# A change to a kernel

A Trainium2 kernel in Tile. Each change is traced through the code before it is run; then its result is given, and at the end why.

## The inputs

From the reference program:

~~~python
D_MODEL = 1024
BATCH = 1
SEQ = 512
DEPTH = 1
HEAD_DIM_A = 64
WIDTH_A = D_MODEL // 2
N_HEADS_A = WIDTH_A // HEAD_DIM_A
HEAD_DIM_B = 64
WIDTH_B = D_MODEL // 2
N_HEADS_B = WIDTH_B // HEAD_DIM_B
CONV_K = 5
CHUNK = 64
N_DIR = 2
N_GROUPS = 4
EXPERTS_PER_GROUP = 8
N_EXPERTS = N_GROUPS * EXPERTS_PER_GROUP
TOP_K = 2
D_EXPERT = D_MODEL // 4
N_MOD = 6
EPS = 1e-6
NEG_INF = -1e30
SPLIT_WIDTHS = (3 * WIDTH_A, WIDTH_A, 2 * N_DIR * N_HEADS_A,
                2 * WIDTH_B, WIDTH_B, WIDTH_B, 2 * N_DIR * N_HEADS_B, 2 * D_MODEL)
D_IN = sum(SPLIT_WIDTHS)
SPLIT_POINTS = tuple(sum(SPLIT_WIDTHS[: i + 1]) for i in range(len(SPLIT_WIDTHS) - 1))
kernel_name = "hybrid_gdn_mlstm_hiermoe_adaln"
~~~

The reference program's inputs, by name, type and shape:

~~~text
x: float32 [1, 512, 1024]
c: float32 [1, 1024]
ada_w: float32 [1, 1024, 6144]
ada_b: float32 [1, 6144]
norm_mix_g: float32 [1, 1024]
norm_ffn_g: float32 [1, 1024]
w_in: float32 [1, 1024, 6208]
gdn_conv_w: float32 [1, 5, 1536]
gdn_a_log: float32 [1, 2, 8]
gdn_dt_bias: float32 [1, 2, 8]
gdn_norm_g: float32 [1, 64]
mlstm_conv_w: float32 [1, 5, 1024]
mlstm_i_bias: float32 [1, 2, 8]
mlstm_f_bias: float32 [1, 2, 8]
mlstm_norm_g: float32 [1, 512]
w_branch_a: float32 [1, 512, 1024]
w_branch_b: float32 [1, 512, 1024]
w_out: float32 [1, 1024, 1024]
router_group: float32 [1, 1024, 4]
router_expert: float32 [1, 1024, 32]
w_gate: float32 [1, 32, 1024, 256]
w_up: float32 [1, 32, 1024, 256]
w_down: float32 [1, 32, 256, 1024]
final_norm_g: float32 [1024]
~~~

## The kernel

This version passes the check below. Parts that the changes do not touch are left out, as marked.

~~~python
from contextlib import ExitStack
from itertools import chain, islice
import concourse.bass as bass
import concourse.tile as tile
from concourse import mybir
F32 = mybir.dt.float32
F32R = mybir.dt.float32r
I32 = mybir.dt.int32
AF = mybir.ActivationFunctionType
OP = mybir.AluOpType
AX = mybir.AxisListType
PSUM = bass.MemoryType.PSUM
D, S, H, HD = 1024, 512, 8, 64
KD = D // 128
NT = S // 128
NCH = S // 64
NE, FE = 32, 256
# ... lines 18 to 63 left out
    same = (i // 64) == (j // 64)
# ... lines 65 to 87 left out
def bcast_rows(ap_tensor, offset, n, parts=128):
    return bass.AP(tensor=ap_tensor, offset=offset, ap=[[0, parts], [1, n]])
def hybrid_kernel(tc, ins, out, consts_in):
    nc = tc.nc
    ctx = ExitStack()
    with ctx:
        _body(tc, nc, ctx, ins, out, consts_in)
def _body(tc, nc, ctx, ins, out, consts_in):
    V, A, G, PE, DMA = nc.vector, nc.scalar, nc.gpsimd, nc.tensor, nc.sync
    x, w_in, ada_w = ins["x"][0], ins["w_in"][0], ins["ada_w"][0]
    pc = ctx.enter_context(tc.tile_pool(name="consts", bufs=1, side="left"))
# ... lines 99 to 105 left out
    def ps(tag, shape=None):
        uid[0] += 1
        n, b = psum["tags"][tag]
        return psum["pool"].tile([128, n], F32, name=f"ps_{tag}{uid[0]}", tag=tag, bufs=b)
# ... lines 110 to 114 left out
    def move(key, dst, src, scale=None, default="a", choices="av"):
# ... lines 116 to 130 left out
    ident = pc.tile([128, 128], F32, name="ident")
    DMA.dma_start(ident, consts_in[:, 0:128])
    cst = sm.tile([128, len(KEPT) - 1, 128], F32, name="cst")
    C = {k: cst[:, i, :] for i, k in enumerate(KEPT[1:])}
# ... lines 135 to 142 left out
    half = pc.tile([128, 16], F32, name="half")
    V.memset(half, -0.5)
    def rsqrt_small(dst, src, n):
        return G.tensor_tensor(dst, src, half[:src.shape[0], :n], op=OP.pow)
# ... lines 147 to 154 left out
    V.tensor_scalar(cT, cT, 0.5, None, op0=OP.mult)
# ... lines 156 to 164 left out
    ppr = pr.enter_context(tc.tile_pool(name="proj", bufs=1, side="right"))
# ... lines 166 to 171 left out
    s1 = st1.enter_context(tc.tile_pool(name="gtmp", bufs=1, side="right"))
# ... lines 173 to 175 left out
    p0 = st0.enter_context(tc.tile_pool(name="start", bufs=1, side="left"))
# ... lines 177 to 179 left out
    RAWP = nb("wraw", 2, 3)
    def load_w(src, n, name, first=False):
        raw = ppr.tile([128, KD, 128], F32, name=name + "_raw", tag="wraw", bufs=RAWP)
# ... lines 183 to 192 left out
    EARLY = [512, 0, 640, 128]
    early = {}
    def early_w(i):
        if i == 0:
            early[i] = load_w([(w_in[:, 2048:2080], 0, 32), (w_in[:, 4128:4160], 32, 32)], 64, "wg"), 64
        else:
            c0 = EARLY[i - 1]
            early[i] = load_w([(w_in[:, c0:c0 + 128], 0, 128)], 128, f"w{c0}", i > 1), 128
    adaw = {}
    def ada_load(q):
        adaw[q] = p0.tile([128, KD, 2, 256], F32, name=f"adaw{q}", tag="adaw", bufs=3)
        for b in range(2):
            c0 = b * D + q * 256
# ... lines 206 to 217 left out
    ss = p0.tile([128, NT], F32, name="ss")
# ... lines 219 to 238 left out
    in_order = ctx.enter_context(ExitStack())
    in_order.enter_context(tc.manual_schedule(engines={mybir.EngineType.PE}))
# ... lines 241 to 268 left out
    for nm, n in (("gdn_conv_w", 12), ("mlstm_conv_w", 8)):
# ... lines 270 to 282 left out
        if c0 in EARLY:
# ... lines 284 to 300 left out
    for i, nm in enumerate(("gdn_dt_bias", "mlstm_f_bias", "mlstm_i_bias", "gdn_a_log")):
# ... lines 302 to 315 left out
    V.tensor_scalar(bet, bet, 0.5, 0.5, op0=OP.mult, op1=OP.add)
# ... lines 317 to 319 left out
    A.activation(az, az, AF.Exp, scale=-1.0)
    ea = s1.tile([128, 16], F32, name="ea")
    A.activation(ea, bias[:, 3], AF.Exp)
    A.activation(az, az, AF.Ln, bias=1.0)
    V.scalar_tensor_tensor(zf, zf, 0.0, az, op0=OP.max, op1=OP.add)
# ... lines 325 to 361 left out
    tmp = s1.tile([128, NT, 2, 16], F32, name="yrow")
# ... lines 363 to 389 left out
    def mlstm_scalars():
        st1 = ctx.enter_context(ExitStack())
        s1 = st1.enter_context(tc.tile_pool(name="mtmp", bufs=1, side="left"))
# ... lines 393 to 395 left out
        V.tensor_tensor(aa, ii, yb, op=OP.subtract)
# ... lines 397 to 461 left out
        for _ in range(n):
# ... lines 463 to 469 left out
        A.activation(th, p, AF.Tanh, scale=0.5)
# ... lines 471 to 493 left out
        A.activation(th, ac, AF.Tanh, scale=0.5)
        sh = (lambda a: a.rearrange("p (n c) -> p n c", n=NCH)) if len(dst.shape) == 3 else (lambda a: a)
        V.scalar_tensor_tensor(dst, sh(th), 1.0, sh(ac), op0=OP.add, op1=OP.mult)
# ... lines 497 to 504 left out
    def to_scan(src, d, hp, swap):
        for hh in range(2):
            r0 = (1 - hh if swap else hh) * 64
# ... lines 508 to 526 left out
    def gdn_pair(hp):
# ... lines 528 to 533 left out
        for j, col0 in ((0, 512), (1, 0)):
            p = proj_tile(col0 + hp * 128)
            nm = f"{j}_{hp}"
# ... lines 537 to 548 left out
        A.activation(nrm, nrm, AF.Exp, scale=-0.5)
# ... lines 550 to 581 left out
    def gdn_value(hp):
        p = proj_tile(1024 + hp * 128)
        nm = f"v{hp}"
# ... lines 585 to 598 left out
        for _ in g_:
# ... lines 600 to 646 left out
    mdr = dram("mdr", [4, D])
# ... lines 648 to 655 left out
    def mod_chunk(q):
        i, c0 = q // 4, (q % 4) * 256
# ... lines 658 to 663 left out
        for h in range(2):
# ... lines 665 to 667 left out
            for k in range(4):
                kk = h * 4 + k
# ... lines 670 to 697 left out
    pb = stB.enter_context(tc.tile_pool(name="mlstm", bufs=1, side="right"))
# ... lines 699 to 701 left out
    def mlstm_pair(hp):
# ... lines 703 to 713 left out
        A.activation(to, p, AF.Tanh, scale=0.5)
# ... lines 715 to 746 left out
        tot = pb.tile([128, 2, 2, NT, 65], F32, name=f"tot{hp}", tag="tot", bufs=nb("tot", 1, 2))
# ... lines 748 to 806 left out
        hv = hb.rearrange("p t h c -> p h t c")
# ... lines 808 to 825 left out
        V.scalar_tensor_tensor(to, to, 1.0, p, op0=OP.add, op1=OP.mult)
# ... lines 827 to 903 left out
    def scan():
        px_ = stC.enter_context(tc.tile_pool(name="scan", bufs=1, side="left"))
        z = None
        for s in range(NCH):
# ... lines 908 to 915 left out
            for hh in range(2):
                s_ = halves[hh]
                for d in range(2):
                    both(f"zv{s}{hh}{d}", z[s_, hh, d], vp[s_, :, ch[d]],
                         bes[s_, s, d].unsqueeze(2).to_broadcast([64, 4, 64]), OP.mult, "g")
# ... lines 921 to 927 left out
            if s < NCH - 1:
                vs = px_.tile([128, 2, 4, 64], F32, name=f"vs{s}", tag="vs", bufs=nb("vs", 1, 2))
                V.tensor_tensor(vs, pv, eks[:, s].unsqueeze(3).to_broadcast([128, 2, 4, 64]), op=OP.mult)
# ... lines 931 to 933 left out
            if s < NCH - 1:
                p = ps("c")
                pu = p.rearrange("p (d a j) -> p d a j", d=2, a=4)
                for d in range(2):
                    for hp in range(4):
                        for hh in range(2):
                            PE.matmul(pu[halves[1 - hh], d, hp], kst[halves[hh], hp, ch[d]], vs[halves[hh], d, hp],
                                      start=True, stop=True)
                nz = px_.tile([128, 2, 2, 4, 64], F32, name=f"z{s + 1}", tag="z", bufs=2)
                for hh in range(2):
                    s_ = halves[1 - hh]
                    if s:
                        both(f"nz{s}{hh}", nz[s_, hh], z[s_, hh], egw[s_, s].unsqueeze(3).to_broadcast([64, 2, 4, 64]),
                             OP.mult, "g")
                        V.tensor_tensor(nz[s_, hh], nz[s_, hh], pu[s_], op=OP.add)
                    else:
                        move(f"nz{s}{hh}", nz[s_, hh], pu[s_])
# ... lines 951 to 968 left out
    for i in range(2):
        DMA.dma_start(grw[0:4, i * 64:i * 64 + 64], bass.AP(tensor=ins["gdn_norm_g"].tensor,
                      offset=ins["gdn_norm_g"].offset, ap=[[0, 4], [1, 64]]))
    DMA.dma_start(grw[4:8], ins["mlstm_norm_g"].rearrange("a (k p) -> (a k) p", p=128))
    p = ps("m")
    PE.transpose(p[:, :8], grw, C["ident"][:8, :8])
    V.tensor_scalar(gcol, p[:, :8], 0.5, None, op0=OP.mult)
    def branch_operand(i, src):
        move(f"bh{i}", brT[i // 4][0][:, i % 4], src, gcol[:, i:i + 1])
        V.scalar_tensor_tensor(brT[i // 4][1][:, i % 4], src, gcol[:, i:i + 1], brT[i // 4][0][:, i % 4].bitcast(F32),
                               op0=OP.mult, op1=OP.subtract)
    def branch_out(w, i0, j2, fin):
        raw = ppr.tile([128, 4, 256], F32, name=f"br{i0}_{j2}_raw", tag="wraw", bufs=RAWP)
        hi = ppr.tile([128, 4, 256], F32R, name=f"br{i0}_{j2}_hi", tag="whi", bufs=nb("whi", 2, 3))
        lo = ppr.tile([128, 4, 256], F32R, name=f"br{i0}_{j2}_lo", tag="wlo", bufs=nb("wlo", 2, 3))
        DMA.dma_start(raw, w[:, j2 * 256:j2 * 256 + 256].rearrange("(k p) n -> p k n", p=128))
        move(f"bwh{i0}{j2}", hi, raw, choices="avg")
        both(f"bwl{i0}{j2}", lo, raw, hi.bitcast(F32), OP.subtract, "g")
        x0, x1 = brT[i0 // 4]
        for jj in range(2):
            c = slice(jj * 128, jj * 128 + 128)
# ... lines 990 to 994 left out
            fin(j2 * 2 + jj, p)
# ... lines 996 to 999 left out
    def first_branch():
        for hp in range(4):
# ... lines 1002 to 1004 left out
            if eng(f"s2{hp}", "a", "avg") == "a":
                A.activation(s2, o, AF.Square)
# ... lines 1007 to 1009 left out
            V.tensor_reduce(r, s2, axis=AX.X, op=OP.add)
            V.tensor_scalar(r, r, 1.0 / 64, EPS, op0=OP.mult, op1=OP.add)
            rsqrt_small(r, r, NCH)
            both(f"on{hp}", o, o, r.unsqueeze(2).to_broadcast([128, NCH, 64]), OP.mult)
# ... lines 1014 to 1033 left out
    def second_branch():
        def merge(j, p):
# ... lines 1036 to 1039 left out
            both(f"yl{j}", yT[1][:, j], mg, yT[0][:, j].bitcast(F32), OP.subtract)
# ... lines 1041 to 1046 left out
    for c, n in (("p", 5), ("s", 8), ("g", 20), ("m", 28), ("d", 16)):
        for _ in range(n - ORDER_B.count(c) - ORDER_C.count(c) - (ORDER_A.count(c) if c == "g" else 0)):
            take(todo[c], 1)
    stC.close()
    stG.close()
    pE = ctx.enter_context(tc.tile_pool(name="post", bufs=1, side="left"))
    hh = [pE.tile([128, 2, D], F32, name=f"h1{j}", tag="h1", bufs=2) for j in range(2)]
    h1 = [hh[t // 2][:, t % 2] for t in range(NT)]
    low = ctx.enter_context(tc.tile_pool(name="low", bufs=1, side="left"))
    LOW = {"la": 2}
    LOWQ = ("la", "la", "lb", "lc")
    stY = ctx.enter_context(ExitStack())
    pya = stY.enter_context(tc.tile_pool(name="yacc", bufs=1, side="left"))
    yacc = [h1[j // 2][:, j % 2 * S:j % 2 * S + S] for j in range(KD)]
    stBr = ctx.enter_context(ExitStack())
# ... lines 1062 to 1066 left out
    for c in "mgfd":
        while take(todo[c], 1):
            pass
    stBr.close()
    mod_rows()
    stB.close()
    stM.close()
    pY = stY.enter_context(tc.tile_pool(name="ytile", bufs=1, side="left"))
    yT = [pY.tile([128, KD, S], F32R, name=f"yT{i}") for i in range(2)]
    modb = pY.tile([128, D], F32, name="modb")
    DMA.dma_start(modb, bass.AP(tensor=mdr.tensor, offset=mdr.offset + 2 * D, ap=[[0, 128], [1, D]]))
    pO = stY.enter_context(tc.tile_pool(name="outw", bufs=1, side="left"))
    def load_out():
        raws = []
        for q in range(4):
            raw = low.tile([128, 2, 512], F32, name=f"wor{q}", tag=LOWQ[q], bufs=LOW.get(LOWQ[q], 1))
            DMA.dma_start(raw, ins["w_out"][0][q * 256:q * 256 + 256, 0:512]
                          .rearrange("(k p) n -> p k n", p=128))
            raws.append(raw)
        return raws
    def out_weights(raws):
        w = []
        for q, raw in enumerate(raws):
            hi = pO.tile([128, 2, 512], F32R, name=f"woh{q}", tag="woh", bufs=4)
            lo = pO.tile([128, 2, 512], F32R, name=f"wol{q}", tag="wol", bufs=4)
            move(f"woh{q}", hi, raw, choices="avg")
            both(f"wol{q}", lo, raw, hi.bitcast(F32), OP.subtract, "g")
            w.append((hi, lo))
        return w
    for _ in chain(operands(), second_branch()):
        pass
    wo = [out_weights(load_out())]
    for t in range(NT):
        DMA.dma_start(h1[t], x[t * 128:t * 128 + 128])
# ... lines 1101 to 1107 stand in the diff
    stW = ctx.enter_context(ExitStack())
    pw = stW.enter_context(tc.tile_pool(name="expw", bufs=1, side="right"))
    RAW = 9
    EXTRA = 4
    def weight_tile(nm):
        return pw.tile([128, 2048], F32, name="wr" + nm, tag="wraw", bufs=RAW)
    def load_part(r, e, c):
        if c == 2:
            DMA.dma_start(r.rearrange("p (e k n) -> p e k n", e=1, k=2), ins["w_down"][0, e].rearrange("e (k p) n -> p e k n", p=128))
        else:
            for b, nm in enumerate(("w_gate", "w_up")):
                DMA.dma_start(r[:, b * 1024:b * 1024 + 1024], ins[nm][0, e]
                              .rearrange("e (p k) n -> p (e k n)", p=128)[:, c * 1024:c * 1024 + 1024])
    WTS = {}
    h1d = dram("h1d", [S, D])
    order = []
    for e in range(NE + 1):
        order += ([(e, 0), (e, 1)] if e < NE else []) + [(e - 1, 2)] * (e > 0)
    PLACES = RAW + EXTRA + 3
    which = {}
    def slot(nm, i):
        j = i % PLACES
        if j < RAW:
            return weight_tile(nm)
        pool, tag, n = ((pwx, "wx", EXTRA) if j < RAW + EXTRA else (pE, "h1", 2) if j < PLACES - 1 else (pw3, "w3", 1))
        return pool.tile([128, 2048], F32, name="wr" + nm, tag=tag, bufs=n)
    def load_ahead(limit):
        while len(WTS) < min(limit, len(order)):
            i = len(WTS)
            e, c = order[i]
            WTS[e, c] = slot(f"{e}_{c}", i)
            if e >= FIXED and e not in which:
                which[e] = nc.values_load(eid[0:1, e:e + 1], engines=[mybir.EngineType.SP], min_val=0, max_val=NE - 1,
                                          skip_runtime_bounds_check_because="a permutation of the experts")
            load_part(WTS[e, c], slice(e, e + 1) if e < FIXED else bass.ds(which[e], 1), c)
    def kept(shape, name, dt=F32):
        return pk.tile(shape, dt, name=name)
    iot = kept([128, 256], "iot")
    G.iota(iot, pattern=[[1, 256]], base=0, channel_multiplier=0, allow_small_or_imprecise_dtypes=True)
    slots = kept([128, 8], "slots")
    zero = kept([128, 32], "zero")
    V.memset(zero, 0.0)
    acol = kept([128, 2, KD], "acol")
    DMA.dma_start(acol, mdr[0:2].rearrange("i (p k) -> p i k", p=128))
    ss = kept([128, NT], "ss2")
    e12 = kept([128, NT, 2, 4, 8], "e12")
    cnt = kept([128, NT, 32], "cnt")
    base = kept([128, NT, 32], "base")
    local = kept([128, NT, 32], "local")
    eid = kept([128, 32], "eid", I32)
    colsp = kept([128, 32, 2 * NT], "colsp", I32)
    G.memset(colsp[0:1], 0)
    cols = kept([128, 32, 2 * NT], "cols", I32)
# ... lines 1161 to 1166 left out
    cslot, oslot = (kept([128, 32], nm) for nm in ("cslot", "oslot"))
    stR = ctx.enter_context(ExitStack())
    prt = stR.enter_context(tc.tile_pool(name="route", bufs=1, side="right"))
    stT = ctx.enter_context(ExitStack())
    prl = stT.enter_context(tc.tile_pool(name="logits", bufs=1, side="right"))
    rw = prl.tile([128, KD, 36], F32, name="rw")
# ... lines 1173 to 1175 left out
    DMA.dma_start(mrows, mdr[0:2].rearrange("i (k p) -> (i k) p", p=128))
    more_consts(prt, ROUTE)()
    V.tensor_copy(slots, C["slots"][:, 0:8])
    wraw = []
    for q in range(2):
        r = weight_tile(f"o{q}").rearrange("p (k n) -> p k n", k=4)
# ... lines 1182 to 1185 left out
    PE.transpose(p[:, :16], mrows, C["ident"][:16, :16])
    mcol = prl.tile([128, 2, KD], F32, name="mcol")
    V.tensor_copy(mcol.rearrange("p i k -> p (i k)"), p[:, :16])
    rws = prl.tile([128, KD, 36], F32, name="rws")
    V.tensor_tensor(rws, rw, mcol[:, 1].unsqueeze(2).to_broadcast([128, KD, 36]), op=OP.mult)
    rwt = prl.tile([128, 36], F32, name="rwt")
    V.tensor_reduce(rwt, rws.rearrange("p k n -> p n k"), axis=AX.X, op=OP.add)
    V.tensor_tensor(rw, rw, mcol[:, 0].unsqueeze(2).to_broadcast([128, KD, 36]), op=OP.mult)
# ... lines 1194 to 1201 left out
    V.tensor_scalar(rev, iot[:, 0:32], -1.0, 64.0, op0=OP.mult, op1=OP.add)
    V.tensor_scalar(modb, modb, 0.5, None, op0=OP.mult)
    pcnt = ps("m")
    trir, onesr = (prt.tile([128, 128], F32R, name=nm) for nm in ("trir", "onesr"))
    A.activation(trir, C["tri128s1"], AF.Copy)
    A.activation(onesr, C["ones"], AF.Copy)
    gmx = prt.tile([128, NT], F32, name="gmx")
    def logits_in(t, c):
        hT = prl.tile([128, 4, 128], F32, name=f"hT{t}{c}", tag="hT", bufs=2)
        p = ps("c")
        for k in range(4):
            PE.transpose(p[:, k * 128:(k + 1) * 128], h1[t][:, (c * 4 + k) * 128:(c * 4 + k + 1) * 128], C["ident"])
        move(f"lh{t}{c}", hT.rearrange("p k c -> p (k c)"), p)
        sq = prl.tile([128, 512], F32, name=f"sq{t}{c}", tag="sq", bufs=1)
        A.activation(sq, h1[t][:, c * 512:c * 512 + 512], AF.Square, accum_out=s2[:, c, t:t + 1])
# ... lines 1217 to 1220 left out
    def norm_scale(t):
        sc = ss[:, t:t + 1]
        V.tensor_scalar(sc, s2[:, 1, t:t + 1], s2[:, 0, t:t + 1], 1.0 / D, op0=OP.add, op1=OP.mult)
        rsqrt_small(sc, sc, 1)
    def split_x(t, pool, tags, bufs):
        xv = h1[t].rearrange("q (p k) -> q k p", k=KD)
        hi, lo = (pool.tile([128, 1024], F32R, name=f"x{i}_{t}", tag=tags[i], bufs=bufs[i])
                  .rearrange("q (k p) -> q k p", k=KD) for i in range(2))
        if t < 2:
            full = prl.tile([128, 1024], F32, name=f"xf{t}").rearrange("q (k p) -> q k p", k=KD) if t == 0 else xf[0]
            xf.append(full)
            A.activation(full, xv, AF.Copy, scale=ss[:, t:t + 1])
            A.activation(hi, full, AF.Copy)
            G.tensor_tensor(lo, full, hi.bitcast(F32), op=OP.subtract)
        else:
            A.activation(hi, xv, AF.Copy, scale=ss[:, t:t + 1])
            yield
            V.scalar_tensor_tensor(lo, xv, ss[:, t:t + 1], hi.bitcast(F32), op0=OP.mult, op1=OP.subtract)
        xs[t] = hi, lo
        yield
    def choose(t):
        def small(shape, name, dt=F32):
            return prt.tile(shape, dt, name=f"{name}_{t}", tag=name, bufs=2)
        sc = ss[:, t:t + 1]
        V.scalar_tensor_tensor(lg[:, t], lg[:, t], sc, rc, op0=OP.mult, op1=OP.add)
        yield
        V.scalar_tensor_tensor(lg[:, t], pl[:, 144 + t * 36:180 + t * 36], sc, lg[:, t], op0=OP.mult, op1=OP.add)
        yield
        gl, el = lg[:, t, 0:4], lg[:, t, 4:36]
        gq, gi, q, at = small([128, 4], "gq"), small([128, 1], "gi"), small([128, 32], "q"), small([128, 1], "at")
        V.tensor_reduce(gmx[:, t:t + 1], gl, axis=AX.X, op=OP.max)
        yield
        V.scalar_tensor_tensor(gq, gl, gmx[:, t:t + 1], rev[:, 0:4], op0=OP.is_ge, op1=OP.mult)
        yield
        V.tensor_reduce(gi, gq, axis=AX.X, op=OP.max)
# ... lines 1256 to 1258 left out
        V.tensor_tensor(el.rearrange("p (g e) -> p g e", g=4), el.rearrange("p (g e) -> p g e", g=4),
                        gq.unsqueeze(2).to_broadcast([128, 4, 8]), op=OP.add)
        yield
        o = e12[:, t].rearrange("p i g e -> p i (g e)")
        for i in range(2):
            V.tensor_reduce(m12[:, t, i:i + 1], el, axis=AX.X, op=OP.max)
            yield
            V.scalar_tensor_tensor(q, el, m12[:, t, i:i + 1], rev, op0=OP.is_ge, op1=OP.mult)
            yield
            V.tensor_reduce(at, q, axis=AX.X, op=OP.max)
            yield
            V.tensor_scalar(o[:, i], rev, at, None, op0=OP.is_equal)
# ... lines 1271 to 1277 left out
        V.tensor_tensor_scan(es[t][:, 1], es[t][:, 0].bitcast(F32), zero, 0.0, op0=OP.add, op1=OP.add)
        yield
    def run(*gens):
        for g in gens:
            for _ in g:
                pass
    def weave(main, others, n=1):
        i = 0
        for _ in main:
# ... lines 1287 to 1289 left out
        for _ in others:
            pass
    def rank(t, es):
# ... lines 1293 to 1302 left out
        V.tensor_reduce(rowf, row, axis=AX.X, op=OP.add)
# ... lines 1304 to 1318 left out
        for _ in range(lead):
# ... lines 1320 to 1327 left out
    in_order = ctx.enter_context(ExitStack())
    in_order.enter_context(tc.manual_schedule(engines={mybir.EngineType.PE, mybir.EngineType.Activation,
                                                       mybir.EngineType.DVE, mybir.EngineType.Pool}))
    hT, es, ohs, xs, parts, xf = {}, {}, {}, {}, {}, []
    def out_split(q):
        raw = wraw[q]
# ... lines 1334 to 1377 left out
    xall = pm.tile([128, KD, 2 * S + SEG], F32, name="xall")
# ... lines 1379 to 1386 left out
    def dispatch(t, engines, ready=(), part=range(4)):
        for k2, engine in zip(part, engines):
            p = ready[k2] if k2 in ready else bank(t, k2)
            for k in range(2):
                kk = 2 * k2 + k
                po, xo = p[:, k * 256:k * 256 + 256], xall[:, kk, t * 256:t * 256 + 256]
                if engine == "v":
                    V.tensor_scalar(xo, po, acol[:, 0, kk:kk + 1], acol[:, 1, kk:kk + 1], op0=OP.mult, op1=OP.add)
                else:
                    A.activation(xo, po, AF.Identity, scale=acol[:, 0, kk:kk + 1], bias=acol[:, 1, kk:kk + 1])
                yield
    pwx = stX.enter_context(tc.tile_pool(name="expw2", bufs=1, side="left"))
    load_ahead(RAW + EXTRA)
    ready = {}
    pwd = None
    def route_dispatch():
        for t in range(NT):
            yield from dispatch(t, [eng(f"di{t}{k2}", dflt, "av") for k2, dflt in enumerate(("aaav", "aava", "vava", "vava")[t])],
                                ready if t == 0 else ())
    def route_input(t):
        yield from split_x(t, *((low, ("la", "lb"), (2, 1)) if t == NT - 1 else (pwd, ("dh", "dl"), (1, 1))))
# ... lines 1408 to 1411 left out
    def route_columns():
        for t in range(2, NT):
            yield from columns(t)
    def route_ranks():
        for t in range(2, NT):
            rank(t, es[t])
            yield
    def route_counts():
        pv = pcnt[:, 0:384].rearrange("p (t e) -> p t e", t=NT)
        V.tensor_copy(cnt, pv[:, :, 32:64])
        yield
        V.scalar_tensor_tensor(base, cnt, -1.0, pv[:, :, 64:96], op0=OP.mult, op1=OP.add)
        yield
        V.scalar_tensor_tensor(cols.rearrange("p e t -> p t e")[:, 0:NT], iot[:, 0:NT].unsqueeze(2).to_broadcast([128, NT, 32]), 256.0,
                               base, op0=OP.mult, op1=OP.add)
        yield
        for t in range(NT):
            V.tensor_tensor(off[:, t + 1], off[:, t], cnt[:, t], op=OP.add)
            yield
        V.tensor_scalar(cols.rearrange("p e t -> p t e")[:, NT:], off[:, 0:NT], float(CAP), None, op0=OP.min)
# ... lines 1432 to 1434 left out
    def route_groups():
        V.tensor_tensor(ge, lg[:, :, 0:4], gmx.unsqueeze(2).to_broadcast([128, NT, 4]), op=OP.subtract)
        yield
    def route_zero():
        G.memset(xall[:, :, 2 * S:], 0.0)
# ... lines 1440 to 1443 left out
    def route_logits_in():
        nonlocal pwd
        hT[1, NT - 1] = logits_in(NT - 1, 1)
        stT.close()
        pwd = stX.enter_context(tc.tile_pool(name="expd", bufs=1, side="left"))
# ... lines 1449 to 1452 left out
    steps = {"B": route_banks(), "L": route_logits_in(), "O": route_logits_out(), "s": route_scale(),
             "c": last2, "k": cx[0], "D": route_dispatch(), "X": route_input(NT - 2), "Y": route_input(NT - 1), "r": route_ranks(), "C": choose(NT - 1),
             "K": route_columns(), "T": route_counts(), "G": route_groups(), "Z": route_zero()}
    for ch in ROUTE_ORDER:
        next(steps[ch], None)
    run(*steps.values())
    stR.close()
    stP.close()
    psum["pool"] = ctx.enter_context(tc.tile_pool(name="psum2", bufs=1, space=PSUM))
# ... lines 1462 to 1464 left out
    px = stX.enter_context(tc.tile_pool(name="expx", bufs=1, side="left"))
    gt2 = px.tile([128, 768], F32, name="gt2")
    for i, (n, w) in enumerate(((64, 512), (64, 512), (32, 256), (32, 256), (32, 256), (32, 256))):
        r, c, o = ((i, 0, i * 512) if i < 2 else (i - 2, 512, (i - 2) * 256))
        DMA.dma_start(gt2[r * n:r * n + n, c:c + w], bass.AP(tensor=mdr.tensor, offset=mdr.offset + 3 * D + o, ap=[[0, n], [1, w]]))
    ybuf = dram("ybuf", [2 * S, D])
    skip = "the tables are built on the chip from counts that add up to 2*S"
    XW = CAP + SEG
    xin = [pool.tile([128, KD, XW], F32, name=f"xin{i}", tag=tag, bufs=1)
           for i, (pool, tag) in enumerate(((low, "lc"), (pwd, "dh"), (pwd, "dl"), (low, "lb")))]
    for x_ in xin:
        G.memset(x_, 0.0)
    def expert_in(cols, xg):
        vs = nc.values_load_multi_w_load_instructions(
            cols, engines=[mybir.EngineType.Activation], min_val=0, max_val=2 * S,
            skip_runtime_bounds_check_because=skip)[1]
        for t in range(NT):
            o = slice(t * SEG, t * SEG + SEG)
            if len(vs) > NT:
                o = bass.ds(nc.s_assert_within(vs[NT + t], 0, CAP, skip_runtime_bounds_check_because="the table is bounded by CAP")
                            if t else 0, SEG)
            A.activation(xg[:, :, o], xall[:, :, bass.ds(vs[t], SEG)], AF.Copy)
    def up(p, xg, w, wide):
        for n in (64, 32)[:1 + wide]:
            for kk in range(KD):
                r = w[kk // 4].rearrange("p (b k n) -> p b k n", b=2, k=4)[:, :, kk % 4]
                f = dict(start=(kk == 0), stop=(kk == KD - 1))
                if n == 64:
                    for b in range(2):
                        PE.matmul(p[64 * b:64 * b + 64, 0:256], xg[:, kk, 0:64], r[:, b], **f)
                else:
                    for g in range(4):
                        PE.matmul(p[32 * g:32 * g + 32, 256:384], xg[:, kk, 64:96], r[:, g // 2, g % 2 * 128:g % 2 * 128 + 128], **f)
    def activate(p, nm, wide):
        n = 384 if wide else 256
        act = px.tile([64, 384], F32, name="act" + nm, tag="act", bufs=1)[:, 0:n]
        A.activation(act, p[0:64, 0:n], AF.Tanh, scale=0.5)
# ... lines 1502 to 1504 left out
    def turn(act, nm, wide):
        p = ps("m")
        n = CAP if wide else NARROW
        pv = p[:, 0:2 * n].rearrange("p (j c) -> p j c", j=2)
        i64 = C["ident"][0:64, 0:64]
# ... lines 1510 to 1513 left out
        at = px.tile([128, 2, CAP], F32, name="at" + nm, tag="at", bufs=2)[:, :, 0:n]
        A.activation(at, pv, AF.Copy)
        return at
    def down(at, w, wide):
        p = ps("d")
        for j in range(2):
            for c in range(2):
                PE.matmul(p[64 * c:64 * c + 64, 0:512], at[:, j, 0:64], w[:, j * D + c * 512:j * D + c * 512 + 512],
                          start=(j == 0), stop=(j == 1))
        for j in range(2 if wide else 0):
            for c in range(4):
                PE.matmul(p[32 * c:32 * c + 32, 512:768], at[:, j, 64:96], w[:, j * D + c * 256:j * D + c * 256 + 256],
                          start=(j == 0), stop=(j == 1))
        return p
    def gated(p, nm, wide):
        n = 768 if wide else 512
        y = low.tile([128, D], F32, name="y" + nm, tag="la", bufs=2)[:, 0:n]
        V.tensor_tensor(y, p[:, 0:n], gt2[:, 0:n], op=OP.mult)
        return y
    def write(y, ix, parts=1):
        return G.indirect_dma_start(out=ybuf.rearrange("r (a n) -> (r a) n", a=parts), out_offset=bass.IndirectOffsetOnAxis(ap=ix, axis=0),
                                    in_=y, in_offset=None, bounds_check=parts * 2 * S - 1, oob_is_err=False).ins
    def t32(nm, n=32):
        return px.tile([128, n], F32, name=nm)
    jcol, pcol = slots[:, 4:5], slots[:, 5:6]
    tot = off[:, NT]
    big = px.tile([128, NT, 32], F32, name="big")
    first = t32("first")
    idx, idxp = (px.tile([128, 2, 32], I32, name=nm) for nm in ("idx", "idxp"))
    bend, bstart = t32("bend"), t32("bstart")
    nvi = px.tile([128, 1], I32, name="nvi")
    tmp, most, num2 = t32("tmp"), t32("most"), t32("num2", 2)
    def rows_of(idx, tot, first, s=slice(0, NE)):
        for i, (n, s0) in enumerate(((64, 0), (32, 64))):
            parts = 128 // n
            V.tensor_scalar(num2[:, 0:1], pcol, float(n), None, op0=OP.is_ge)
            for j in range(2, parts):
                V.scalar_tensor_tensor(num2[:, 0:1], pcol, float(n * j), num2[:, 0:1], op0=OP.is_ge, op1=OP.add)
            V.scalar_tensor_tensor(num2[:, 1:2], num2[:, 0:1], -float(n), pcol, op0=OP.mult, op1=OP.add)
            V.tensor_scalar(num2[:, 1:2], num2[:, 1:2], float(s0), None, op0=OP.add)
            V.tensor_scalar(tmp[:, s], tot[:, s], num2[:, 1:2], 16384.0, op0=OP.is_le, op1=OP.mult)
            V.tensor_tensor(tmp[:, s], tmp[:, s], first[:, s], op=OP.add)
            V.tensor_scalar(tmp[:, s], tmp[:, s], num2[:, 1:2], float(parts), op0=OP.add, op1=OP.mult)
# ... lines 1557 to 1563 stand in the diff
        V.scalar_tensor_tensor(over, tot, float(NARROW), over, op0=OP.is_gt, op1=OP.max)
        V.tensor_tensor_scan(bstart, over, zero, 0.0, op0=OP.add, op1=OP.add)
        V.scalar_tensor_tensor(tmp, iot[:, 0:32], bstart[:, 31:32], bstart, op0=OP.add, op1=OP.subtract)
        V.scalar_tensor_tensor(rank, bstart, -1.0, tmp, op0=OP.add, op1=OP.subtract)
        V.tensor_tensor(rank, rank, over, op=OP.mult)
        V.tensor_tensor(rank, rank, tmp, op=OP.add)
        V.tensor_tensor(perm, rank.unsqueeze(1).to_broadcast([128, NE - FIXED, 32]),
# ... lines 1571 to 1576 stand in the diff
        V.tensor_reduce(dst[rows, FIXED:], prod[rows], axis=AX.X, op=OP.add)
# ... lines 1578 to 1590 stand in the diff
    rowi = kept([128, NT, 2], "rowi", I32)
    def late_tables():
        for dst, src in ((cslot, cnt), (oslot, off[:, 0:NT])):
            V.tensor_tensor(big, src, slots[:, 0:NT].unsqueeze(2).to_broadcast([128, NT, 32]), op=OP.mult)
            yield
            V.tensor_reduce(dst, big.rearrange("p t e -> p e t"), axis=AX.X, op=OP.add)
            yield
        V.tensor_tensor(big, local, base, op=OP.subtract)
        yield
        V.tensor_tensor(big, big, off[:, 0:NT], op=OP.add)
        yield
        V.tensor_tensor(big, big, first.unsqueeze(1).to_broadcast([128, NT, 32]), op=OP.add)
        yield
        e2 = e12.rearrange("p t i g e -> p t i (g e)")
        for i in range(2):
            V.tensor_tensor(e2[:, :, i], e2[:, :, i], big, op=OP.mult)
            yield
        rowf = tmp[:, 0:NT * 2]
        V.tensor_reduce(rowf, e2.rearrange("p t i e -> p (t i) e"), axis=AX.X, op=OP.add)
        yield
        V.tensor_copy(rowi.rearrange("p t i -> p (t i)"), rowf)
        yield
        A.activation(ge, ge, AF.Exp)
        yield
        V.tensor_reduce(pgr, ge, axis=AX.X, op=OP.add)
        yield
        V.tensor_tensor(e21, m12[:, :, 1], m12[:, :, 0], op=OP.subtract)
        yield
        A.activation(e21, e21, AF.Exp)
        yield
        V.reciprocal(pgr, pgr)
        yield
        V.tensor_scalar(wv[:, 0], e21, 1.0, None, op0=OP.add)
        yield
        V.reciprocal(wv[:, 0], wv[:, 0])
        yield
        V.scalar_tensor_tensor(wv[:, 0], wv[:, 0], 0.5, pgr, op0=OP.mult, op1=OP.mult)
# ... lines 1628 to 1651 stand in the diff
        V.tensor_tensor(bstart, bend, bstart, op=OP.subtract)
        yield
        V.tensor_copy(nvi, bend[:, 31:32])
        yield
    at, py, wrote = {}, {}, []
# ... lines 1657 to 1666 stand in the diff
        y = gated(py.pop(l), f"{l}", wide)
        for i, c in enumerate((slice(0, 512), slice(512, 768))[:1 + wide]):
# ... lines 1669 to 1678 stand in the diff
            pu = ps("m")
            up(pu, xin[e % 4], [WTS[e, c] for c in range(2)], e < WIDE)
            done += 2
            load_ahead(PLACES + done)
# ... lines 1683 to 1689 stand in the diff
            done += 1
            load_ahead(PLACES + done)
            if b >= NE - 2:
                finish(b)
        if e < NE:
# ... lines 1695 to 1701 stand in the diff
    rr = [pw.tile([128, 2048], F32, name=f"rr{t}", tag="wraw", bufs=RAW).rearrange("p (i d) -> p i d", i=2) for t in range(NT)]
# ... lines 1703 to 1771 stand in the diff
                                 in_offset=bass.IndirectOffsetOnAxis(ap=rowi[:, t, i:i + 1], axis=0))
    s4 = t32("s4", 2)
    hv = [hb[t // 2][:, t % 2] for t in range(NT)]
    ctx.enter_context(tc.manual_schedule(engines={mybir.EngineType.Activation, mybir.EngineType.DVE,
                                                  mybir.EngineType.Pool}))
    def add(t, i, c=slice(0, D)):
        V.scalar_tensor_tensor(hv[t][:, c], rr[t][:, i, c], wv[:, i, t:t + 1], hv[t][:, c], op0=OP.mult, op1=OP.add)
    def scale(t):
        sc = ss[:, t:t + 1]
        V.tensor_scalar(sc, sc, 1.0 / D, EPS, op0=OP.mult, op1=OP.add)
# ... lines 1782 to 1806 stand in the diff
    rsqrt_small(sc, sc, 1)
    for c in cs:
        V.tensor_tensor(r1[:, c], hv[last][:, c], fg[:, c], op=OP.mult)
    V.tensor_scalar(r1[:, cs[0]], r1[:, cs[0]], sc, None, op0=OP.mult)
    A.activation(r0[:, cs[1]], r1[:, cs[1]], AF.Copy, scale=sc)
    store(last, r1[:, cs[0]], cs[0])
    store(last, r0[:, cs[1]], cs[1])
_INS = ["x", "c", "ada_w", "ada_b", "norm_mix_g", "norm_ffn_g", "w_in", "gdn_conv_w", "gdn_a_log",
        "gdn_dt_bias", "gdn_norm_g", "mlstm_conv_w", "mlstm_i_bias", "mlstm_f_bias", "mlstm_norm_g",
        "w_branch_a", "w_branch_b", "w_out", "router_group", "router_expert", "w_gate", "w_up", "w_down",
        "final_norm_g"]
_OUTS = [((1, 512, 1024), "float32")]
def kernel(**inputs):
    import numpy as _np
    import concourse.bacc as _bacc
    import concourse.tile as _tile
    from concourse import mybir as _mybir
    from concourse.bass_utils import run_bass_kernel_spmd as _run
    nc = _bacc.Bacc("TRN2", target_bir_lowering=False, num_devices=1)
    arrays, args = {}, {}
    for name in _INS + ["consts"]:
        a = make_consts() if name == "consts" else _np.ascontiguousarray(inputs[name])
        arrays[f"in_{name}_dram"] = a
        args[name] = nc.dram_tensor(f"in_{name}_dram", a.shape, _mybir.dt.from_np(a.dtype), kind="ExternalInput").ap()
    shape, dtype = _OUTS[0]
    out = nc.dram_tensor("out_0_dram", shape, _mybir.dt.from_np(_np.dtype(dtype)), kind="ExternalOutput").ap()
# ... lines 1833 to 1837 left out
~~~

## The check

Each version is built for the chip and then run in the instruction-level simulator with its race detector on. The run must end, and the outputs must be finite and agree with the reference within bounds. A version can fail by a data race, a semaphore race, a deadlock, NaN or inf, wrong values, a read of memory that it has not written, or a refusal by the build. The simulator fills memory that was never written with NaN and refuses most reads of bytes that still belong to an earlier tile. Tile gives a tile its slot at its first write; tiles of one tag take their slots in the order in which the code first writes them, while other ready work may be reordered; a deadlock over slots is found when the kernel is built. The race detector takes semaphore waits and drains, with what follows from them, as order. Queue order serves between TensorE's matmuls and transposes, except in the row-tile case below; on another engine it does not order a compute instruction's write after an earlier compute instruction's read, whatever the distance. It also counts as data races, when nothing orders them, two engines on one PSUM bank and 32-partition quadrant, reads included; two matmuls from different row tiles of one tiling mode into one bank and quadrant; and two Pool instructions in which different Q7 cores both read or both write the same 16 partitions, the cores being counted from each operand's start partition. A wait on an engine's compute instruction covers its earlier compute instructions. Most reads of SBUF or PSUM bytes last written under another tensor's name are refused, padding included.

## Change 1, to the kernel above

~~~diff
--- before.py
+++ after.py
@@ -1101,7 +1101,7 @@
     pr.close()
     stS.close()
     CAP, NARROW = 96, 64
-    FIXED, WIDE = 8, 12
+    FIXED, WIDE = 6, 8
     SEG = 32
     NV = 2 * (2 * S // SEG)
     pk = ctx.enter_context(tc.tile_pool(name="routed", bufs=1, side="right"))
@@ -1557,7 +1557,7 @@
             V.tensor_scalar(idx[:, i, s], tmp[:, s], num2[:, 0:1], None, op0=OP.add)
             yield
     rank, over, perm, prod = t32("rank"), t32("over"), t32("perm", 32 * (NE - FIXED)), t32("prod", 32 * (NE - FIXED))
-    totp, firstp = t32("totp"), t32("firstp")
+    totp, firstp, totm = t32("totp"), t32("firstp"), t32("totm")
     perm, prod = (x_.rearrange("p (s e) -> p s e", e=32) for x_ in (perm, prod))
     def order_of_steps():
         V.tensor_scalar(over, iot[:, 0:32], float(FIXED), None, op0=OP.is_lt)
@@ -1571,6 +1571,20 @@
                         iot[:, FIXED:32].unsqueeze(2).to_broadcast([128, NE - FIXED, 32]), op=OP.is_equal)
         yield from permuted(tmp, iot[:, 0:32], slice(0, 1))
         V.tensor_copy(eid[0:1, FIXED:], tmp[0:1, FIXED:])
+        V.tensor_tensor_scan(first, tot, zero, 0.0, op0=OP.add, op1=OP.add)
+        V.tensor_tensor(first, first, tot, op=OP.subtract)
+    def held():
+        V.tensor_reduce(most, cnt.rearrange("p t e -> p e t"), axis=AX.X, op=OP.max)
+        yield
+        V.tensor_scalar(over, rank, float(WIDE), None, op0=OP.is_ge)
+        V.scalar_tensor_tensor(over, tot, float(NARROW), over, op0=OP.is_gt, op1=OP.mult)
+        yield
+        V.scalar_tensor_tensor(over, tot, float(CAP), over, op0=OP.is_gt, op1=OP.max)
+        V.scalar_tensor_tensor(over, most, float(SEG), over, op0=OP.is_gt, op1=OP.max)
+        yield
+        V.tensor_tensor(totm, tot, over, op=OP.mult)
+        V.tensor_tensor(totm, tot, totm, op=OP.subtract)
+        yield
     def permuted(dst, table, rows=slice(0, 128)):
         V.tensor_tensor(prod[rows], perm[rows], table[rows].unsqueeze(1).to_broadcast([rows.stop, NE - FIXED, 32]), op=OP.mult)
         yield
@@ -1578,13 +1592,15 @@
         yield
     def tables():
         one = slice(0, 1)
+        yield from held()
+        yield from rows_of(idx, totm, first)
         for t in range(NT):
             yield from permuted(tmp, base[:, t], one)
             V.tensor_scalar(colsp[one, FIXED:, t], tmp[one, FIXED:], 256.0 * t, None, op0=OP.add)
             if t:
                 yield from permuted(tmp, off[:, t], one)
                 V.tensor_scalar(colsp[one, FIXED:, NT + t], tmp[one, FIXED:], float(CAP), None, op0=OP.min)
-        yield from permuted(totp, tot)
+        yield from permuted(totp, totm)
         yield from permuted(firstp, first)
         yield from rows_of(idxp, totp, firstp, slice(FIXED, NE))
         yield from late_tables()
@@ -1628,24 +1644,12 @@
         yield
         V.tensor_tensor(wv[:, 1], wv[:, 0], e21, op=OP.mult)
         yield
-        V.tensor_reduce(most, cnt.rearrange("p t e -> p e t"), axis=AX.X, op=OP.max)
-        yield
-        V.tensor_scalar(bstart, most, float(SEG), None, op0=OP.is_gt)
-        yield
-        V.scalar_tensor_tensor(bstart, tot, float(CAP), bstart, op0=OP.is_gt, op1=OP.max)
-        yield
-        V.tensor_scalar(rank, rank, float(WIDE), None, op0=OP.is_ge)
-        yield
-        V.scalar_tensor_tensor(rank, tot, float(NARROW), rank, op0=OP.is_gt, op1=OP.mult)
-        yield
-        V.tensor_tensor(bstart, bstart, rank, op=OP.max)
-        yield
         V.tensor_scalar(bend, most, float(SEG), 1.0, op0=OP.is_gt, op1=OP.add)
         yield
         for b in range(2, 128 // SEG):
             V.scalar_tensor_tensor(bend, most, float(SEG * b), bend, op0=OP.is_gt, op1=OP.add)
             yield
-        V.tensor_tensor(bstart, bstart, bend, op=OP.mult)
+        V.tensor_tensor(bstart, over, bend, op=OP.mult)
         yield
         V.tensor_tensor_scan(bend, bstart, zero, 0.0, op0=OP.add, op1=OP.add)
         yield
@@ -1657,10 +1661,6 @@
     for i in range(2):
         expert_in(cols[0:1, i], xin[i])
     for _ in order_of_steps():
-        pass
-    V.tensor_tensor_scan(first, tot, zero, 0.0, op0=OP.add, op1=OP.add)
-    V.tensor_tensor(first, first, tot, op=OP.subtract)
-    for _ in rows_of(idx, tot, first):
         pass
     def finish(l):
         wide = l < WIDE
@@ -1669,10 +1669,81 @@
             wrote.append(write(y[:, c], (idx if l < FIXED else idxp)[:, i, l:l + 1], 2 + 2 * i))
             if len(wrote) > 1:
                 tc.declare_no_dep(wrote[-1], wrote[-2], reason="the experts' rows are disjoint, and so are an expert's slots")
+    def overflow():
+        nblk = nc.values_load(nvi[0:1, 0:1], min_val=0, max_val=NV, skip_runtime_bounds_check_because=skip)
+        with tc.For_i(0, nblk, 1) as i:
+            num = t32("num", 1)
+            V.tensor_copy(num, iot[:, bass.ds(i, 1)])
+            one = most
+            V.tensor_scalar(one, bend, num, None, op0=OP.is_le)
+            ef = t32("ef", 1)
+            V.tensor_reduce(ef, one, axis=AX.X, op=OP.add)
+            ei = px.tile([128, 1], I32, name="ei")
+            V.tensor_scalar(ei, ef, float(NE - 1), None, op0=OP.min)
+            V.tensor_scalar(one, iot[:, 0:32], ef, None, op0=OP.is_equal)
+            def of_expert(nm, table):
+                v = t32(nm, 1)
+                V.tensor_tensor(tmp, one, table, op=OP.mult)
+                V.tensor_reduce(v, tmp, axis=AX.X, op=OP.add)
+                return v
+            b0 = of_expert("b0", bstart)
+            V.tensor_tensor(b0, num, b0, op=OP.subtract)
+            V.tensor_scalar(b0, b0, float(SEG), None, op0=OP.mult)
+            jj = t32("jj", 1)
+            V.tensor_tensor(jj, jcol, b0, op=OP.add)
+            V.tensor_tensor(big, base, one.unsqueeze(1).to_broadcast([128, NT, 32]), op=OP.mult)
+            c0 = t32("c0", NT)
+            V.tensor_reduce(c0, big, axis=AX.X, op=OP.add)
+            V.scalar_tensor_tensor(c0, iot[:, 0:NT], 256.0, c0, op0=OP.mult, op1=OP.add)
+            ci = px.tile([128, NT], I32, name="ci")
+            V.tensor_scalar(ci, c0, b0, 2.0 * S, op0=OP.add, op1=OP.min)
+            ix = px.tile([128, 1], I32, name="ixv")
+            far = of_expert("far", cslot)
+            V.tensor_scalar(far, far, jj, 4096.0, op0=OP.is_le, op1=OP.mult)
+            for nm, table in (("r0", oslot), ("r1", first)):
+                V.tensor_tensor(far, far, of_expert(nm, table), op=OP.add)
+            V.tensor_tensor(ix, far, jj, op=OP.add)
+            ev = nc.values_load(ei[0:1, 0:1], engines=[mybir.EngineType.SP], min_val=0, max_val=NE - 1,
+                                skip_runtime_bounds_check_because=skip)
+            raw = [weight_tile(f"v_{c}") for c in range(3)]
+            for c in range(3):
+                load_part(raw[c], bass.ds(ev, 1), c)
+            gtv = weight_tile("gtv")[:, 0:D]
+            DMA.dma_start(gtv, bass.AP(tensor=mdr.tensor, offset=mdr.offset + 3 * D, ap=[[0, 128], [1, D]]))
+            x_in = xin[0]
+            expert_in(ci[0:1], x_in)
+            pu = ps("m")
+            for kk in range(KD):
+                r = raw[kk // 4].rearrange("p (b k n) -> p b k n", b=2, k=4)[:, :, kk % 4]
+                PE.matmul(pu.rearrange("q (b n) -> q b n", b=2), x_in[:, kk], r, start=(kk == 0), stop=(kk == KD - 1))
+            act = xin[1].rearrange("p k n -> p (k n)")[:, 0:FE]
+            A.activation(act, pu[:, 0:FE], AF.Tanh, scale=0.5)
+            V.scalar_tensor_tensor(act, act, 1.0, pu[:, 0:FE], op0=OP.add, op1=OP.mult)
+            V.tensor_tensor(act, act, pu[:, FE:2 * FE], op=OP.mult)
+            p = ps("m")
+            for j in range(2):
+                PE.matmul(p[:, j * 128:j * 128 + 128], act[:, j * 128:j * 128 + 128], C["ident"], start=True, stop=True)
+            atv = xin[1].rearrange("p k n -> p (k n)")[:, 512:768]
+            A.activation(atv, p[:, 0:256], AF.Copy)
+            p = ps("d")
+            for j in range(2):
+                for c in range(2):
+                    PE.matmul(p[:, c * 512:(c + 1) * 512], atv[:, j * 128:j * 128 + 128],
+                              raw[2][:, j * D + c * 512:j * D + (c + 1) * 512], start=(j == 0), stop=(j == 1))
+            y = low.tile([128, D], F32, name="yv", tag="la", bufs=2)
+            V.tensor_tensor(y, p, gtv, op=OP.mult)
+            write(y, ix)
     late = tables()
     done = 0
     for e in range(NE + 1):
         b, l = e - 1, e - 2
+        if e == NE - 2:
+            run(late)
+            in_order.close()
+            overflow()
+            in_order = ctx.enter_context(ExitStack())
+            in_order.enter_context(tc.manual_schedule(engines={mybir.EngineType.PE, mybir.EngineType.Activation,
+                                                               mybir.EngineType.DVE, mybir.EngineType.Pool}))
         if 0 <= l < NE - 2:
             finish(l)
         if e < NE:
@@ -1683,7 +1754,7 @@
             act = activate(pu, f"{e}", e < WIDE)
             if e + 2 < NE:
                 expert_in((cols if e + 2 < FIXED else colsp)[0:1, e + 2], xin[(e + 2) % 4])
-            for _ in range(3):
+            for _ in range(4):
                 next(late, None)
         if b >= 0:
             py[b] = down(at[b], WTS[b, 2], b < WIDE)
@@ -1695,7 +1766,6 @@
             at[e] = turn(act, f"{e}", e < WIDE)
             for _ in range(0 if e > 8 else 2):
                 next(late, None)
-    run(late)
     in_order.close()
     fg = pw.tile([128, 2048], F32, name="fg", tag="wraw", bufs=RAW)[:, 0:D]
     DMA.dma_start(fg, bass.AP(tensor=ins["final_norm_g"].tensor, offset=ins["final_norm_g"].offset, ap=[[0, 128], [1, D]]))
@@ -1703,69 +1773,6 @@
     hb = [pw.tile([128, 2048], F32, name=f"hb{j}", tag="wraw", bufs=RAW).rearrange("p (t d) -> p t d", t=2) for j in range(2)]
     for j in range(2):
         DMA.dma_start(hb[j], h1d[j * 256:j * 256 + 256].rearrange("(t p) d -> p t d", p=128))
-    nblk = nc.values_load(nvi[0:1, 0:1], min_val=0, max_val=NV, skip_runtime_bounds_check_because=skip)
-    with tc.For_i(0, nblk, 1) as i:
-        num = t32("num", 1)
-        V.tensor_copy(num, iot[:, bass.ds(i, 1)])
-        one = most
-        V.tensor_scalar(one, bend, num, None, op0=OP.is_le)
-        ef = t32("ef", 1)
-        V.tensor_reduce(ef, one, axis=AX.X, op=OP.add)
-        ei = px.tile([128, 1], I32, name="ei")
-        V.tensor_scalar(ei, ef, float(NE - 1), None, op0=OP.min)
-        V.tensor_scalar(one, iot[:, 0:32], ef, None, op0=OP.is_equal)
-        def of_expert(nm, table):
-            v = t32(nm, 1)
-            V.tensor_tensor(tmp, one, table, op=OP.mult)
-            V.tensor_reduce(v, tmp, axis=AX.X, op=OP.add)
-            return v
-        b0 = of_expert("b0", bstart)
-        V.tensor_tensor(b0, num, b0, op=OP.subtract)
-        V.tensor_scalar(b0, b0, float(SEG), None, op0=OP.mult)
-        jj = t32("jj", 1)
-        V.tensor_tensor(jj, jcol, b0, op=OP.add)
-        V.tensor_tensor(big, base, one.unsqueeze(1).to_broadcast([128, NT, 32]), op=OP.mult)
-        c0 = t32("c0", NT)
-        V.tensor_reduce(c0, big, axis=AX.X, op=OP.add)
-        V.scalar_tensor_tensor(c0, iot[:, 0:NT], 256.0, c0, op0=OP.mult, op1=OP.add)
-        ci = px.tile([128, NT], I32, name="ci")
-        V.tensor_scalar(ci, c0, b0, 2.0 * S, op0=OP.add, op1=OP.min)
-        ix = px.tile([128, 1], I32, name="ixv")
-        far = of_expert("far", cslot)
-        V.tensor_scalar(far, far, jj, 4096.0, op0=OP.is_le, op1=OP.mult)
-        for nm, table in (("r0", oslot), ("r1", first)):
-            V.tensor_tensor(far, far, of_expert(nm, table), op=OP.add)
-        V.tensor_tensor(ix, far, jj, op=OP.add)
-        ev = nc.values_load(ei[0:1, 0:1], engines=[mybir.EngineType.SP], min_val=0, max_val=NE - 1,
-                            skip_runtime_bounds_check_because=skip)
-        raw = [weight_tile(f"v_{c}") for c in range(3)]
-        for c in range(3):
-            load_part(raw[c], bass.ds(ev, 1), c)
-        gtv = pwx.tile([128, 2048], F32, name="gtv", tag="wx", bufs=EXTRA)[:, 0:D]
-        DMA.dma_start(gtv, bass.AP(tensor=mdr.tensor, offset=mdr.offset + 3 * D, ap=[[0, 128], [1, D]]))
-        x_in = low.tile([128, KD, NT * SEG], F32, name="xgv", tag="lc", bufs=1)
-        expert_in(ci[0:1], x_in)
-        pu = ps("m")
-        for kk in range(KD):
-            r = raw[kk // 4].rearrange("p (b k n) -> p b k n", b=2, k=4)[:, :, kk % 4]
-            PE.matmul(pu.rearrange("q (b n) -> q b n", b=2), x_in[:, kk], r, start=(kk == 0), stop=(kk == KD - 1))
-        act = low.tile([128, KD, NT * SEG], F32, name="actv", tag="lb", bufs=1).rearrange("p k n -> p (k n)")[:, 0:FE]
-        A.activation(act, pu[:, 0:FE], AF.Tanh, scale=0.5)
-        V.scalar_tensor_tensor(act, act, 1.0, pu[:, 0:FE], op0=OP.add, op1=OP.mult)
-        V.tensor_tensor(act, act, pu[:, FE:2 * FE], op=OP.mult)
-        p = ps("m")
-        for j in range(2):
-            PE.matmul(p[:, j * 128:j * 128 + 128], act[:, j * 128:j * 128 + 128], C["ident"], start=True, stop=True)
-        atv = pwd.tile([128, KD, XW], F32, name="atv", tag="dh", bufs=1).rearrange("p k n -> p (k n)")[:, 0:256]
-        A.activation(atv, p[:, 0:256], AF.Copy)
-        p = ps("d")
-        for j in range(2):
-            for c in range(2):
-                PE.matmul(p[:, c * 512:(c + 1) * 512], atv[:, j * 128:j * 128 + 128],
-                          raw[2][:, j * D + c * 512:j * D + (c + 1) * 512], start=(j == 0), stop=(j == 1))
-        y = low.tile([128, D], F32, name="yv", tag="la", bufs=2)
-        V.tensor_tensor(y, p, gtv, op=OP.mult)
-        write(y, ix)
     for t in range(NT):
         for i in range(2):
             G.indirect_dma_start(out=rr[t][:, i], out_offset=None, in_=ybuf,
@@ -1782,25 +1789,26 @@
         rsqrt_small(sc, sc, 1)
     def store(t, ap, c=slice(0, D)):
         DMA.dma_start(out[0, t * 128:(t + 1) * 128, c], ap)
+    def final(t):
+        V.scalar_tensor_tensor(rr[t][:, 1], hv[t], ss[:, t:t + 1], fg, op0=OP.mult, op1=OP.mult)
+        store(t, rr[t][:, 1])
     last = NT - 1
     for t in range(last):
         add(t, 0)
+        add(t, 1)
+        A.activation(rr[t][:, 0], hv[t], AF.Square, accum_out=ss[:, t:t + 1])
         if t:
             scale(t - 1)
-            A.activation(rr[t - 1][:, 0], hv[t - 1], AF.Copy, scale=ss[:, t - 1:t])
-            G.tensor_tensor(rr[t - 1][:, 1], rr[t - 1][:, 0], fg, op=OP.mult)
-            store(t - 1, rr[t - 1][:, 1])
-        add(t, 1)
-        A.activation(rr[t][:, 0], hv[t], AF.Square, accum_out=ss[:, t:t + 1])
+    for t in range(last - 1):
+        final(t)
     add(last, 0)
-    scale(last - 1)
     cs = [slice(i * 512, i * 512 + 512) for i in range(2)]
     r0, r1 = rr[last][:, 0], rr[last][:, 1]
     for i, c in enumerate(cs):
         add(last, 1, c)
         A.activation(r0[:, c], hv[last][:, c], AF.Square, accum_out=s4[:, i:i + 1])
-    V.scalar_tensor_tensor(rr[last - 1][:, 1], hv[last - 1], ss[:, last - 1:last], fg, op0=OP.mult, op1=OP.mult)
-    store(last - 1, rr[last - 1][:, 1])
+    scale(last - 1)
+    final(last - 1)
     sc = ss[:, last:NT]
     V.tensor_scalar(s4[:, 0:1], s4[:, 0:1], D * EPS, None, op0=OP.add)
     V.tensor_scalar(sc, s4[:, 1:2], s4[:, 0:1], 1.0 / D, op0=OP.add, op1=OP.mult)
~~~

### Trace

1. The hunks, in order.
- FIXED 8→6, WIDE 12→8. This alters the ranges of `eid`, `colsp`, `perm` and `prod`, and of `idx` against `idxp`.
- New tile `totm`; `perm` and `prod` widen with NE-FIXED.
- `first` moves into `order_of_steps`. A new generator `held` builds `most`, `over` and `totm`.
- `tables` begins with `held` and `rows_of(idx, totm, first)`. `totp` is permuted from `totm`.
- `late_tables` loses its own overflow mask and uses `over`.
- The eager `rows_of(idx, tot, first)` goes.
- `overflow()` moves from after the loop to e=30. Its tiles now come from tag `wraw` (`gtv`) and from `xin[0]` and `xin[1]`.
- Late steps per trip go from 3+2 to 4+2. `run(late)` moves to e=30.
- The final norm of tiles 0 to 2 uses one Vector instruction per tile, `final`, in a new order.

2. Does FIXED=6 let a weight load read `eid` too early? Entries e of `order` start at index 2+3(e-1). `load_ahead(RAW + EXTRA)` places indices 0..12, ending in (4,1). Even 16 places end at index 15, (5,1), and 5<6, so `which` is not consulted. The first dynamic entry is (6,0), index 17, requested at e=0 with limit 16+2=18. By then `for _ in order_of_steps(): pass` has run to its end, `V.tensor_copy(eid[0:1, FIXED:], ...)` included. The bound is exact, but it holds.

3. Is `first` written before its readers? The scan and the subtract follow the last yield of `order_of_steps`, and exhausting the generator executes them. Their first reader is `rows_of` inside `tables`, later on the same engine, and Tile supplies the wait.

4. Is `idx` written before `finish(0)` at e=2? `held` yields four times, and `rows_of` once per i, so twice. Trip 0 takes 4+2=6 steps, and the sixth stops just after `idx[:, 1]`. Two trips give 12 steps; `idx` needs six.

5. Is `colsp` ready for its first use? That is e+2=6, so e=4, before that trip's own steps. 24 steps were taken in trips 0..3. After the first six, the t loop yields 2+4+4+4=14, total 20; the last `colsp` write runs at step 21, in trip 3. `idxp` finishes at step 26, in trip 4; its first use is `finish(6)` at e=8. Both are traced before their readers.

6. Is the mask right now that `overflow` precedes four regular writes? For a flagged expert `over`=1, so `totm = tot - tot*over` is 0. In `rows_of`, the test `tot <= num2` adds 16384 to every row of that expert. Times `parts` this lies beyond `parts * 2 * S - 1`, and `oob_is_err=False` drops it. The regular path therefore never writes a flagged expert's rows, so order against `overflow` does not alter values. An unflagged expert has `totm=tot`.
For e<6 `over` begins at 1, so rank=e, below WIDE, and such an expert is flagged only through CAP or SEG. Positions 8 and up run narrow, and `rank >= WIDE` with `tot > 64` flags those that do not fit. A position of 6 or 7 handles 96 rows. The block table takes `bstart = over*bend`, the same set of experts.

7. Does anything clobber `over`, `rank` or `most` between `held` and `late_tables`? `permuted` writes `prod` and its target; `rows_of` writes `tmp`, `num2` and its target, `idx` or `idxp`. Neither touches those three. `one = most` overwrites `most` only inside `overflow`, after `run(late)`. `nvi`, `cslot`, `oslot`, `bend` and `bstart` are likewise complete there.

8. Can four `wraw` tiles be had at e=30? By the end of trip 29 done = 60+29 = 89, and the limit 105 has placed all 96 entries. Entries not yet consumed are 89..95. Modulo 16 these are 9,10,11,12 (`wx`), 13,14 (`h1`) and 15 (`w3`). None is in `wraw`; entries 80..88, its last nine, are consumed by trips before 30. So `v_0`, `v_1`, `v_2` and `gtv` find slots. All four `wx` places are live, and `gtv` no longer asks for one. `fg`, `hb` and `rr` come later, seven tiles for nine slots.

9. Are `xin[0]` and `xin[1]` idle? Experts 30 and 31 sit in `xin[2]` and `xin[3]`, copied in at e=28 and e=29. `xin[0]` and `xin[1]` held 28 and 29, whose `up` is already issued. Each is 8*128=1024 floats; `expert_in(ci[0:1], ...)` has four values and fills 4*32=128 columns of every k. `act` takes 0:256 and `atv` 512:768, disjoint. Activation writes `act`, Vector rewrites it, TensorE reads it; all are in SBUF and fp32. No reader of these two follows the loop.

10. PSUM. At e=30 `overflow()` precedes `finish(28)`, so `py[28]` still occupies a `d` tile while the loop body asks for `ps("d")`. With one `d` buffer this would be a slot cycle; with two, the tile of `py[27]` is free, popped in trip 29. Each `d` tile is 1024 fp32, two banks of the eight, so two fit beside four single-bank `m` tiles. The tag counts stand in lines 1462 to 1464, left out. The `m` tiles of expert 29 have been read by trip 29's instructions.

11. DRAM order in `ybuf`. The loop's `write(y, ix)` is not appended to `wrote`, so its edges are not declared away. `finish(28)` removes only its pair with `finish(27)`. The rows are disjoint by step 6. Now the final gathers follow `finish(30)` and `finish(31)` without the loop between them. The pair (31, 30) is declared independent, and the gathers must wait for both. The Trainium skill's DMA page says two DMAs through the same engine are not ordered; whether Tile's access history keeps both writers is not traced here. `declare_no_dep` names only a pair of writes, never the gather. This remains a residual risk.

12. Scheduling. `in_order.close()` runs before `overflow()`, a fresh stack is entered after it, and the last `in_order.close()` closes that one. All weight loads on SP were traced before the loop. With `nblk` 0 no value after the loop depends on its body.

13. Tail. Vector order is: adds for 0; adds for 1; `scale(0)`; adds for 2; `scale(1)`; `final(0)`; `final(1)`; adds for 3; `scale(2)`; `final(2)`. `final(t)` needs `pow` on Pool after `scale(t)`, which needs the Square of t, issued before it; no wait points forward. `rr[t][:, 1]` is read by `add(t, 1)` before `final` overwrites it. The operands are SBUF fp32, with a [128,1] scalar. The value hv*ss*fg equals the former product.

14. Space. `perm` and `prod` grow from 3072 to 3328 bytes each and `totm` adds 128, so 640 bytes per partition. `overflow` takes no new storage. The total cannot be formed.

15. Weighing. No printed line yields a fault. The riskiest new access is the set of weight tiles taken in mid-stream at e=30, closed by `j = i % PLACES`: entries 89 to 95 avoid `wraw`. What remains is the unseen `d` buffer count, a possible deadlock, then the gather's wait on both last writers. The forecast is that the version passes.

Verdict before the run: it passes the check (chance of passing: 74 in 100).

### Result

The version passed the check. It also gave the right result on a Trainium2 chip.

## Why change 1 passed

A near version deadlocked:

~~~text
DeadlockException: Deadlock detected!
Tile gtv_8487 (needed by I-8429, BassTileLoopBlock from kernel.py::1674) is waiting for a slot of tag 'wx' of pool 'expw2' (bufs=4); all of that tag's slots are held by wr29_2_8143, wr30_0_8107, wr30_1_8140, wr31_0_8175.
If the tiles on a line above must be live at the same time, raise bufs= for their tag or give some of them another tag.
  line 1843, in kernel: with _tile.TileContext(nc) as tc:
~~~

From that version to this one:

~~~diff
--- before.py
+++ after.py
@@ -1709,5 +1709,5 @@
             for c in range(3):
                 load_part(raw[c], bass.ds(ev, 1), c)
-            gtv = pwx.tile([128, 2048], F32, name="gtv", tag="wx", bufs=EXTRA)[:, 0:D]
+            gtv = weight_tile("gtv")[:, 0:D]
             DMA.dma_start(gtv, bass.AP(tensor=mdr.tensor, offset=mdr.offset + 3 * D, ap=[[0, 128], [1, D]]))
             x_in = xin[0]
@@ -1755,5 +1755,5 @@
             if e + 2 < NE:
                 expert_in((cols if e + 2 < FIXED else colsp)[0:1, e + 2], xin[(e + 2) % 4])
-            for _ in range(3):
+            for _ in range(4):
                 next(late, None)
         if b >= 0:
@@ -1784,10 +1784,8 @@
     def add(t, i, c=slice(0, D)):
         V.scalar_tensor_tensor(hv[t][:, c], rr[t][:, i, c], wv[:, i, t:t + 1], hv[t][:, c], op0=OP.mult, op1=OP.add)
-    def rsqrt(sc):
-        V.tensor_tensor(sc, sc, half[:, 0:1], op=OP.pow)
     def scale(t):
         sc = ss[:, t:t + 1]
         V.tensor_scalar(sc, sc, 1.0 / D, EPS, op0=OP.mult, op1=OP.add)
-        rsqrt(sc)
+        rsqrt_small(sc, sc, 1)
     def store(t, ap, c=slice(0, D)):
         DMA.dma_start(out[0, t * 128:(t + 1) * 128, c], ap)
@@ -1802,5 +1800,6 @@
         if t:
             scale(t - 1)
-            final(t - 1)
+    for t in range(last - 1):
+        final(t)
     add(last, 0)
     cs = [slice(i * 512, i * 512 + 512) for i in range(2)]
@@ -1814,5 +1813,5 @@
     V.tensor_scalar(s4[:, 0:1], s4[:, 0:1], D * EPS, None, op0=OP.add)
     V.tensor_scalar(sc, s4[:, 1:2], s4[:, 0:1], 1.0 / D, op0=OP.add, op1=OP.mult)
-    rsqrt(sc)
+    rsqrt_small(sc, sc, 1)
     for c in cs:
         V.tensor_tensor(r1[:, c], hv[last][:, c], fg[:, c], op=OP.mult)
~~~

The easiest place to break was slot supply at e=30, where the block loop now runs while regular weights are still waiting. Three trips of the expert loop, e=30 to 32, are still to come; they use the gate and up weights of experts 30 and 31 and the `down` weights of 29 to 31, so `order` entries 89 to 95 are live. With `j = i % PLACES` and 16 places, entries 89 to 92 sit in the four `wx` slots, 93 and 94 in `h1`, and 95 in `w3`. The nine `wraw` slots last held entries 80 to 88, all consumed by the end of trip 29. `gtv = weight_tile("gtv")[:, 0:D]` therefore takes a `wraw` slot beside the three `v_` tiles.

The near version asked for `tag="wx", bufs=EXTRA` there. Its message says `gtv_8487`, needed by the `BassTileLoopBlock` I-8429, waits while `wr29_2_8143`, `wr30_0_8107`, `wr30_1_8140` and `wr31_0_8175` hold all of `wx`. Those are entries 91, 89, 90 and 92. Their readers, the matmuls of `up` and `down` after the loop, first write `m` and `d` tiles, and tiles of one tag are first written in code order, behind the loop's own `m` and `d` tiles; so the loop waits on tiles whose readers come behind it. The rule, from the message and the code: a tile asked for inside the loop needs a slot that is free, or one whose holder's last reader is not bound to come behind the loop.

The trace in hindsight. The forecast was right. Step 8 decided it: it listed the `wx` entries 89 to 92 and noted that `gtv` no longer asks for one, which is the near version's exact fault. The recounts agree: 89 weights consumed, limit 105 over 96 entries, seven late tiles for nine slots, step 21 for the last `colsp` write, 640 bytes of growth.

Step 10 rested on left-out lines for the `d` buffer count and guessed the number of `m` tiles; the result shows no slot cycle there. Step 11 left open whether the gathers wait for both last writers; the passing run reported no race. The simulator pass alone settles nothing about the chip; the separate chip result was right for the run made.

To carry over. When a loop block is moved ahead of work whose tiles are already loaded, list which slots of each tag are held by tiles still used after the loop, and check that every tile the loop requests has a slot outside that list.
